# A change to a kernel

A Trainium2 kernel in raw Bass. Each change is traced through the code before it is run; then its result is given, and at the end why.

## The inputs

From the reference program:

~~~python
D_MODEL = 1024
BATCH = 1
SEQ = 512
DEPTH = 2
CHUNK = 64
CONV_W = 4
BR_W = 512
N_BRANCH = 3
DN_HEADS = 4
DN_DK = 128
DN_DV = 128
LRU_W = BR_W
LRU_BLOCKS = 8
LRU_BLK = LRU_W // LRU_BLOCKS
LRU_C = 8.0
LA_HEADS = 8
LA_HD = 64
LA_PAST = 8
LA_BAND = (LA_PAST + 1) * CHUNK
REL_CLIP = 128
MEM_LEN = 256
XA_HEADS = 4
XA_HD = D_MODEL // XA_HEADS
D_FF = 2816
ALPHA = (2 * DEPTH) ** 0.25
BETA = (8 * DEPTH) ** -0.25
LN_EPS = 1e-5
NORM_EPS = 1e-6
NEG_INF = -1e30
SPLITS = (DN_HEADS * DN_DK, DN_HEADS * DN_DK, DN_HEADS * DN_DV, DN_HEADS * DN_DV,
          DN_HEADS, DN_HEADS, LRU_W, LRU_W, LA_HEADS * LA_HD, LA_HEADS * LA_HD,
          LA_HEADS * LA_HD, N_BRANCH * D_MODEL)
N_IN = sum(SPLITS)
kernel_name = "hybrid_deltanet_rglru_chunkattn_deepnorm"
~~~

The reference program's inputs, by name, type and shape:

~~~text
x: float32 [1, 512, 1024]
mem: float32 [1, 256, 1024]
ln_g: float32 [2, 4, 1024]
ln_b: float32 [2, 4, 1024]
ffn_w12: float32 [2, 2, 1024, 5632]
ffn_w3: float32 [2, 2, 2816, 1024]
mix_w_in: float32 [2, 1024, 7688]
dn_conv_w: float32 [2, 4, 1536]
dn_a_log: float32 [2, 4]
dn_dt_bias: float32 [2, 4]
dn_norm_w: float32 [2, 128]
lru_conv_w: float32 [2, 4, 512]
lru_conv_b: float32 [2, 512]
lru_gate_w: float32 [2, 2, 8, 64, 64]
lru_gate_b: float32 [2, 2, 512]
lru_lambda: float32 [2, 512]
la_rel_bias: float32 [2, 8, 257]
w_branch: float32 [2, 3, 512, 1024]
mix_w_out: float32 [2, 1024, 1024]
xa_wq: float32 [2, 1024, 1024]
xa_wkv: float32 [2, 1024, 2048]
xa_wo: float32 [2, 1024, 1024]
~~~

## The kernel

This version passes the check below. Parts that the changes do not touch are left out, as marked.

~~~python
from contextlib import ExitStack
import numpy as np
import concourse.bass as bass
# ... lines 4 to 9 stand in the diff
P = 128
DEPTH = 2
SEQ = 512
# ... lines 13 to 19 left out
HA = 8
# ... lines 21 to 24 left out
HN = 4
CH = SEQ // P
# ... lines 27 to 34 left out
LEVELS = 7
# ... lines 36 to 44 left out
def mixer_tiles():
    tiles, unit = [], 0
    def add(kind, a, b, at=0, ends=True):
# ... lines 48 to 84 left out
FILL_LRU = 12
# ... lines 86 to 94 stand in the diff
FILL_END = PARTS_TO[INDEX["gate", 0, 1]]
def filled_before(h, step):
    at = DN_PE.index((h, step))
    return min(FILL_END, 4 * PARTS[0] + FILL_LRU + sum(parts_before(*x) for x in DN_PE[:at + 1]))
def parts_before(h, step):
    return FILL_AHEAD.get((h, step), FILL.get(step, 0) if (h, step) in CORE else 0)
# ... lines 101 to 112 left out
P_LCW = P_CW + HN * 12
P_LCB = P_LCW + KB * 4
# ... lines 115 to 124 left out
X_VALUES_OUT = 2
# ... lines 126 to 133 stand in the diff
def tokens(half):
# ... lines 135 to 159 left out
class StepSignal:
    def __init__(self, handle, steps, start=0):
        self.sem, self.steps, self.next, self.start = handle, steps, 0, start
# ... lines 163 to 168 left out
    def done(self, ins, *step):
        assert self.steps[self.next % len(self.steps)] == step, (step, self.steps[self.next % len(self.steps)])
        self.next += 1
        return ins.then_inc(self.sem, 1)
class Chain:
    def __init__(self, eng, handle):
        self.eng, self.sem, self.n = eng, handle, 0
    def link(self, ins):
        self.n += 1
        ins.then_inc(self.sem, 1)
        self.eng.wait_ge(self.sem, self.n)
def delta_steps(ahead, beside, core, tail, end):
    steps = [x for s in range(LEVELS) for x in beside(s, 0, -1)] + ahead(0)
    for h in range(HN):
        steps += core(h, lambda s: beside(s, h + 1, h - 1))
        steps += tail(h, ahead(h + 1))
    return steps + end(HN - 1)
def only(h, *steps):
    return [(h, x) for x in steps] if 0 <= h < HN else []
def pe_beside(s, n, p):
    return {1: only(n, "decay_rows"), 4: only(p, "rms_cols") + only(n, "norm_cols"), 5: only(n, "k_spread"),
            6: only(n, "q_spread")}.get(s, [])
# ... lines 191 to 203 stand in the diff
def act_tail(h, ahead):
    return only(h, "w") + only(h - 1, "y_hi") + ahead + only(h, "o", "o_sq")
# ... lines 206 to 230 stand in the diff
                  | {4 * p + 21 + n: ("g_arg", p, n) for p in range(KB) for n in range(2)}
# ... lines 232 to 237 left out
LRU_ACT += [(f"q{p}",) for p in range(KB)] + [(f"y_hi{p}",) for p in range(KB)]
# ... lines 239 to 245 stand in the diff
        def sb(name, shape, dt=F32, scope=ctx):
            return scope.enter_context(nc.sbuf_tensor(name, shape, dt))
# ... lines 248 to 250 left out
        raw = sb("raw", [P, SLOTS, UNIT])
# ... lines 252 to 257 stand in the diff
        y_sum = sb("y_sum", [P, SEQ])
# ... lines 259 to 270 left out
        with ExitStack() as mix:
# ... lines 272 to 301 left out
            with ExitStack() as dn:
                yah = sb("yah", [P, KB, SEQ], F32R, dn)
                yal = sb("yal", [P, KB, SEQ], F32R, dn)
                with ExitStack() as heads:
                    dt_ = sb("decay", [P, CH, P], F32, heads)
                    mt = sb("mt", [P, CH, P], F32, heads)
                    qk = sb("qk", [P, CH, P], F32, heads)
                    kg = sb("kg", [P, CH, P], F32, heads)
                    kd = sb("kd", [P, CH, P], F32, heads)
# ... lines 311 to 335 left out
        tt = tmp[3].rearrange("p (c m) -> p c m", c=CH)
# ... lines 337 to 345 stand in the diff
        ext_stored, bias_loaded, mem_loaded, out_stored = sem("ext_stored"), sem("bias_loaded"), sem("mem_loaded"), sem("out_stored")
# ... lines 347 to 372 left out
        turned, turned_out = Signal(sem("turned"), HA * CH), Signal(sem("turned_out"), HA * CH)
# ... lines 374 to 382 left out
        dn_pe, dn_act, dn_dve = (StepSignal(sem(n), steps) for n, steps in (("dn_pe", DN_PE), ("dn_act", DN_ACT), ("dn_dve", DN_DVE)))
# ... lines 384 to 392 left out
        aux = ctx.enter_context(nc.psum_tensor("aux", [P, 4, SEQ], F32))
        B4, B5, B6, B7 = (aux[:, n, :] for n in range(4))
# ... lines 395 to 404 left out
        def tiles(bank):
            bank = bank[:, :]
            return bank.rearrange("p (c m) -> p c m", c=CH)
# ... lines 408 to 413 left out
        def _(sp):
            x_rows = xT.rearrange("(k p) t -> p k t", p=P)
            for s in range(SLOTS):
                sp.dma_start(raw[:, s, :], stream[s]).then_inc(unit_loaded[s], 16)
                if 1 <= s < 3:
                    sp.dma_start(xf[:, :, tokens(s - 1)], x_rows[:, :, tokens(s - 1)]).then_inc(x_loaded[s - 1], 16)
            with sp.Fori(1, ROUNDS) as i:
                for s in range(SLOTS):
                    sp.wait_ge(unit_split, i * SLOTS + (s - SLOTS + 1))
                    sp.dma_start(raw[:, s, :], stream[i * SLOTS + s]).then_inc(unit_loaded[s], 16)
# ... lines 424 to 428 left out
            sp.wait_ge(out_stored, 2 * KD * 16)
# ... lines 430 to 435 stand in the diff
            pool.memset(eps_l2[:, :], 4 * NORM_EPS).then_inc(consts_set, 1)
            pool.memset(eps_0[:, :], 0.0).then_inc(consts_set, 1)
            pool.memset(rms_w[:, :], 4.0 / P).then_inc(consts_set, 1)
            def low(s):
                pool.tensor_tensor(wl[:, s, :], raw[:, s, :], wh[:, s, :].bitcast(F32), ALU.subtract).then_inc(unit_split, 1)
# ... lines 441 to 453 left out
            for l in range(DEPTH):
# ... lines 455 to 458 left out
                for odd in range(2):
                    pool.memset(aq[head_rows(1 - odd), :, odd, :], 0.0).then_inc(q_padded.sem, 1)
                    pool.wait_ge(q_padded.sem, q_padded.at(l, odd + 1))
# ... lines 462 to 467 left out
        def _(pe):
            def mm(out, w, x, start=True, stop=True):
                return pe.matmul(out, w, x, start=start, stop=stop, skip_group_check=True)
# ... lines 471 to 578 left out
            def split_tiles(l, name, norm, pieces):
                tiles_ = SPLIT[norm]
                for half in range(2):
                    steps = [(d, u, k, at, ready) for d in tiles_ for u, k, at, ready in pieces(d)]
# ... lines 583 to 640 left out
            def attention(l):
# ... lines 642 to 678 left out
                def turn(n):
# ... lines 680 to 725 left out
            def rg_lru(l):
                pe.wait_ge(lru_dve.sem, lru_dve.after(l, f"conv{KB - 1}"))
                pe.wait_ge(mix_par_loaded[0], l * 16 + 16)
                for p in range(KB):
                    if p >= 2:
                        pe.wait_ge(lru_dve.sem, lru_dve.after(l, f"xi{p - 2}"))
                    for g in range(2):
                        mm(aux[:, 2 * (p % 2) + g, :], gate_w[:, g, p, :], lc[:, p, :]).then_inc(lru_gates.sem, 1)
# ... lines 734 to 773 left out
            def delta(l):
                def dve(h, step):
                    pe.wait_ge(dn_dve.sem, dn_dve.after(l, h, step))
                def act(h, step):
                    pe.wait_ge(dn_act.sem, dn_act.after(l, h, step))
                def filled(h, step):
                    fill(l, parts_before(h, step))
# ... lines 781 to 793 left out
                def beside(s, n, p):
                    if s == 1 and n < HN:
                        if n:
                            dve(n - 1, "qk")
                        done(mm(B5, ident[0:HN, n:n + 1].broadcast_to([HN, P]), rows[0:HN, :]), n, "decay_rows")
                    if s == 4:
                        if n < HN:
                            filled(n, "norm_cols")
                            act(n, "exp_g")
                            dve(n, "decay_min")
                        else:
                            dve(n - 1, "qk")
                        if p >= 0:
                            squares_summed(p)
                        if n < HN:
                            act(n, "sq1")
                            columns(0, y_sum[:, :])
                            act(n, "sq0")
                            done(columns(1, sq_sum[:, :]), n, "norm_cols")
                    if s == 5 and n < HN:
                        dve(n - 1, "rate")
                        spread(n, 0, "k_spread")
                    if s == 6 and n < HN:
                        if p >= 0:
                            dve(p, "o_normed")
                        else:
                            dve(n, "k_normed")
                        spread(n, 1, "q_spread")
# ... lines 822 to 830 left out
                def keys_turned(n):
                    filled(n, "k_turned")
                    dve(n, "m")
# ... lines 834 to 843 stand in the diff
                    if h:
# ... lines 845 to 853 left out
                    for c in range(CH):
                        tok = slice(c * P, (c + 1) * P)
                        last = mm(tiles(B5)[:, c, :], dc[:, 1, tok], dc[:, 0, tok])
                    done(last, h, "kq")
                    filled(h, "inv0_turned")
# ... lines 859 to 866 stand in the diff
                            if h + 1 < HN:
                                dve(h + 1, "k_normed")
                            else:
# ... lines 870 to 898 stand in the diff
                    if h + 1 < HN:
                        dve(h + 1, "k_normed")
                        keys_by_keys(h + 1)
                    for c in range(CH):
# ... lines 903 to 918 left out
                        o = tiles(B5)[:, c, :]
# ... lines 920 to 929 stand in the diff
                for c in range(CH):
                    last = mm(B5[:, 2 * CH + c:2 * CH + c + 1], lr[:, HN - 1, c * P:(c + 1) * P], rms_w[:, :])
                dn_pe.done(last, HN - 1, "rms_cols")
                fill(l, parts_before(HN - 1, "o_spread"))
                pe.wait_ge(dn_dve.sem, dn_dve.after(l, HN, "rate"))
# ... lines 935 to 996 left out
            def cross_attention(l):
# ... lines 998 to 1009 left out
                def turn(n):
# ... lines 1011 to 1051 left out
                split_tiles(l, "x_out", 2, lambda d: [(UNIT0["x_out"] + d, k, k, None) for k in range(KD)])
            pe.sem_inc(att_out.sem, 1)
# ... lines 1054 to 1060 stand in the diff
                attention(l)
# ... lines 1062 to 1075 left out
        def _(act):
            chain = Chain(act, act_step)
            def fn(out, in_, func, **kw):
                return act.activation(out, in_, func, **kw)
            def tile_ready(l, name, n):
                act.wait_ge(acc_ready.sem, acc_ready.at(l, TILE0[name] + 1) + n)
            def ffn_inner(l, which):
                up = f"ffn_up{which}"
                with act.Fori(0, KF // 2) as i:
                    for m in range(2):
                        tile_ready(l, up, i * 4 + 2 * m)
                        act.wait_ge(freed_d.sem, freed_d.at(l, FREE_D[up] + 2 * m) + i * 4)
                        fn(tmp[0][:, :], acc[:, 2 * m, :], ACT.Tanh, scale=0.5).then_inc(silu_th.sem, 1)
                        act.wait_ge(freed_d.sem, freed_d.at(l, FREE_D[up] + 2 * m + 2) + i * 4)
                        fn(hh[:, i * 2 + m, :], tmp[2][:, :], ACT.Copy).then_inc(inner_hi.sem, 1)
# ... lines 1091 to 1135 left out
            def attention(l):
# ... lines 1137 to 1146 left out
                for t in range(CH):
                    tile_ready(l, "att_v", t)
                    fn(av[:, t, :], acc[:, t, :], ACT.Copy).then_inc(freed_a.sem, 1)
                act.wait_ge(lam_arg.sem, lam_arg.at(l, 1))
                fn(lam[:, 2, :], lam[:, 1, :], ACT.Exp, scale=-1.0).then_inc(lam_exp.sem, 1)
                act.wait_ge(cols_ready.sem, cols_ready.at(l, 1))
                fn(cols[:, 2, :, :], cols[:, 0, :, :], ACT.Exp).then_inc(cols_exp.sem, 1)
                for m in range(2):
                    act.wait_ge(bias_flipped.sem, bias_flipped.at(l, m + 3))
                    fn(bias[:, 2 * m + 4:2 * m + 6, :], aux[:, m + 2, :].rearrange("p (h k) -> p h k", h=2),
                       ACT.Copy).then_inc(bias_copied_late.sem, 1)
                def turned_copy(n):
                    h, i = divmod(n, CH)
                    act.wait_ge(turned.sem, turned.at(l, n + 1))
                    act.wait_ge(att_out.sem, att_out.at(l, h))
                    fn(pt[:, 0:i + 1, i * P:(i + 1) * P], tiles(aux[:, 2 + n % 2, :])[:, 0:i + 1, :],
                       ACT.Copy).then_inc(turned_out.sem, 1)
                def out_copy(h):
                    act.wait_ge(att_out.sem, att_out.at(l, h + 1))
                    r = head_rows(h)
                    fn(yc_h[r, h // 2, :], acc[r, h % 2, :], ACT.Copy).then_inc(yc_hi.sem, 1)
                for n in range(HA * CH):
# ... lines 1169 to 1171 left out
                    fn(s, s, ACT.Exp, bias=neg_max[:, n:n + 1], accum_out=row_sum[:, n:n + 1]).then_inc(exps.sem, 1)
# ... lines 1173 to 1181 left out
            def lru_beside(l, n):
                step, p = LRU_BESIDE_ACT.get(n, (None, None))
                if step == "x":
                    tile_ready(l, "lru_x", p)
                    fn(lx[:, p, :], acc[:, 2 + p % 2, :], ACT.Copy).then_inc(freed_a.sem, 1)
                elif step == "g_sq":
# ... lines 1188 to 1191 left out
                    fn(lg[:, p, :], acc[:, 2 + p % 2, :], ACT.Copy).then_inc(freed_a.sem, 1)
# ... lines 1193 to 1195 left out
            def rg_lru(l):
                def dve(step):
                    act.wait_ge(lru_dve.sem, lru_dve.after(l, step))
                def own(step):
                    act.wait_ge(lru_act.sem, lru_act.after(l, step))
# ... lines 1201 to 1226 left out
            def delta_rows(l):
                act.wait_ge(row_arg.sem, row_arg.at(l, 1))
                fn(tmp[1][0:HN, :], tmp[0][0:HN, :], ACT.Exp, scale=-1.0)
                fn(nea[0:HN, 0:1], par[0:HN, P_ALOG:P_ALOG + 1], ACT.Exp).then_inc(row_exp.sem, 1)
                fn(rows[32:32 + HN, :], B7[32:32 + HN, :], ACT.Tanh, scale=0.5).then_inc(beta_th.sem, 1)
            def mixer_tile(l, t):
                kind, a, b = MIXER[t][:3]
                tile_ready(l, "mixer", t)
                if kind == "proj":
# ... lines 1236 to 1239 left out
                    fn(dx[:, b, :] if b < 3 else dz[:, a % 2, :], acc[:, t % 4, :], ACT.Copy).then_inc(freed_a.sem, 1)
# ... lines 1241 to 1256 left out
            def delta(l):
                act.wait_ge(cols_exp.sem, cols_exp.at(l, 1))
                def dve(h, step):
                    act.wait_ge(dn_dve.sem, dn_dve.after(l, h, step))
                def pe_(h, step):
                    drain(l, filled_before(h, step))
                    act.wait_ge(dn_pe.sem, dn_pe.after(l, h, step))
# ... lines 1264 to 1272 left out
                def beside(s, n, p):
                    dc, hc = dc2[n % 2], hc2[n % 2]
                    if s == 1 and n < HN:
                        if n:
                            dve(n - 1, "q_dec")
                        pe_(n, "decay_rows")
                        done(fn(eg[:, :], B5, ACT.Exp), n, "exp_g")
# ... lines 1280 to 1290 stand in the diff
                        done(fn(sq_sum[:, :], dc[:, 0, :], ACT.Tanh, scale=0.5), n, "th0")
# ... lines 1292 to 1297 stand in the diff
                        else:
                            pe_(p, "rms_cols")
                        roots(0 if n < HN else 2, 3 if p >= 0 else 2, n - 1)
                        if n < HN:
                            dve(n, "conv2")
                            done(fn(y_sum[:, :], dc[:, 2, :], ACT.Tanh, scale=0.5), n, "th2")
                        if p >= 0:
                            z_tanh(p)
# ... lines 1306 to 1311 left out
                for s in range(LEVELS):
                    beside(s, 0, -1)
                keys_out(0)
                for h in range(HN):
# ... lines 1316 to 1325 stand in the diff
                    if h:
# ... lines 1327 to 1336 left out
            def merge(l):
                def split(d):
                    act.wait_ge(merged.sem, merged.at(l, d + 1))
                    fn(mh[:, d, :], xf[:, d, :], ACT.Copy).then_inc(merged_hi.sem, 1)
# ... lines 1341 to 1347 left out
            def memory_load(l):
                tile_ready(l, "mixer", INDEX["up", 2, KD - 1])
                act.dma_start(mraw[:, :, :], memT.rearrange("(k p) t -> p k t", p=P)).then_inc(mem_loaded, 16)
            def memory_split(l):
                act.wait_ge(mem_loaded, l * 16 + 16)
                fn(meh[:, :, :], mraw[:, :, :], ACT.Copy).then_inc(mem_hi.sem, 1)
            def cross_attention(l):
                def query_out(name, n, d, bank):
                    tile_ready(l, name, n)
                    fn(xq[:, d, :], acc[:, bank, :], ACT.Copy, scale=(DM // HX) ** -0.5).then_inc(freed_a.sem, 1)
                def high(n):
# ... lines 1359 to 1361 left out
                    fn(wh[:, n % SLOTS, :], raw[:, n % SLOTS, :], ACT.Copy).then_inc(hi_by_act, 1)
# ... lines 1363 to 1365 left out
                for n in range(KD):
# ... lines 1367 to 1369 left out
                    fn(xk[:, n, :], acc[:, n % 4, 0:MEM], ACT.Copy).then_inc(freed_a.sem, 1)
# ... lines 1371 to 1377 left out
                def out_copy(h):
                    for m in range(2):
                        act.wait_ge(x_att_out.sem, x_att_out.at(l, 2 * h + m + 1))
                        fn(oh[:, 2 * h + m, :], acc[:, 2 + m, :], ACT.Copy).then_inc(xo_hi.sem, 1)
                for n in range(HX * CH):
# ... lines 1383 to 1391 left out
                    if n == X_VALUES_OUT:
                        for t in range(4):
                            tile_ready(l, "mem_v", t)
                            fn(xv[:, t // 2, (t % 2) * SEQ:(t % 2 + 1) * SEQ], acc[:, t, :], ACT.Copy).then_inc(freed_a.sem, 1)
# ... lines 1396 to 1400 left out
            def mixer_loads(l):
                act.dma_start(gate_w[:, :, :, :], gate_w_d[l]).then_inc(mix_par_loaded[0], 16)
                act.dma_start(ba_w, ba_w_d[l]).then_inc(mix_par_loaded[1], 16)
                act.dma_start(ext[:, P - 1:3 * P - 1], table_d[l][:, 0:2 * P]).then_inc(mix_par_loaded[2], 16)
            act.sem_inc(freed_a.sem, 4)
            for half in range(2):
                act.wait_ge(x_loaded[half], 16)
                for k in range(KD):
                    fn(xh[:, k, tokens(half)], xf[:, k, tokens(half)], ACT.Copy).then_inc(x_hi.sem, 1)
            for l in range(DEPTH):
                drained[0] = KB
                act.wait_ge(x_hi.sem, x_hi.before(l))
                act.dma_start(par[:, :], par_d[l]).then_inc(par_loaded, 16)
# ... lines 1414 to 1417 left out
                act.dma_start(ext_d, ext[:, :]).then_inc(ext_stored, 16)
# ... lines 1419 to 1436 left out
        def _(dve):
            chain = Chain(dve, dve_step)
            link = chain.link
            tt_, ts_, stt_ = dve.tensor_tensor, dve.tensor_scalar, dve.scalar_tensor_tensor
# ... lines 1441 to 1444 left out
            def ffn_inner(l, which):
                up = f"ffn_up{which}"
                with dve.Fori(0, KF // 2) as i:
                    for m in range(2):
                        j = i * 2 + m
                        dve.wait_ge(silu_th.sem, silu_th.at(l, which * KF + 1) + j)
                        stt_(tmp[1][:, :], tmp[0][:, :], 1.0, acc[:, 2 * m, :], ALU.add, ALU.mult).then_inc(freed_d.sem, 1)
# ... lines 1452 to 1603 left out
            def lru_rates(l):
                lam_p = par[:, P_LAM:P_LAM + KB]
                link(ts_(lam[:, 0, :], lam_p, -1.0, None, ALU.mult))
                tt_(lam[:, 1, :], lam[:, 0, :], lam_p, ALU.max).then_inc(lam_arg.sem, 1)
# ... lines 1608 to 1613 left out
            def lru_beside(l, n):
                step, p, part = LRU_BESIDE_DVE.get(n, (None, None, None))
                if step == "conv":
                    dve.wait_ge(freed_a.sem, freed_a.at(l, FREE_A["lru_x"] + p + 1))
                    ins = conv_part(part, lc[:, p, :], lx[:, p, :], lambda tap: col(P_LCW + 4 * p + tap), col(P_LCB + p))
# ... lines 1619 to 1629 left out
            def rg_lru(l):
                def act_(step):
                    dve.wait_ge(lru_act.sem, lru_act.after(l, step))
                done = lru_dve.done
                def own(step):
                    dve.wait_ge(lru_dve.sem, lru_dve.after(l, step))
# ... lines 1636 to 1656 left out
            def delta_rows(l):
# ... lines 1658 to 1662 left out
                tt_(tmp[0][r, :], tmp[0][r, :], row_f, ALU.max).then_inc(row_arg.sem, 1)
# ... lines 1664 to 1675 left out
                dve.tensor_copy(cols[:, 0, :, :], tiles(B6)[:, :, 0:HN]).then_inc(cols_ready.sem, 1)
            drained = [KB]
            def mixer_tile(l, t):
# ... lines 1679 to 1691 left out
                tt_(xf[:, d, :], xf[:, d, :], gate, ALU.add).then_inc((partial if r else merged).sem, 1)
# ... lines 1693 to 1697 left out
            def head_conv(l, n, m):
                dve.wait_ge(freed_a.sem, freed_a.at(l, FREE_A["mixer"] + MIXER_A[INDEX["proj", n, m]]))
                dn_dve.done(conv(dc2[n % 2][:, m, :], dx[:, m, :], lambda tap: col(12 * n + P_CW + 4 * m + tap)), n, f"conv{m}")
            def delta(l):
                def act_(h, step):
                    dve.wait_ge(dn_act.sem, dn_act.after(l, h, step))
                def pe_(h, step):
                    drain(l, filled_before(h, step))
                    dve.wait_ge(dn_pe.sem, dn_pe.after(l, h, step))
                def own(h, step):
                    dve.wait_ge(dn_dve.sem, dn_dve.after(l, h, step))
# ... lines 1709 to 1714 stand in the diff
                    done(stt_(x, th[:, :], 1.0, x, ALU.add, ALU.mult), n, f"silu{m}")
# ... lines 1716 to 1728 left out
                def y_low(p):
                    act_(p, "y_hi")
                    done(low(yal[:, p, :], li[:, p, :], yah[:, p, :]), p, "y_lo")
# ... lines 1732 to 1737 stand in the diff
                            last = ts_(dt_[:, c, :], tiles(B5)[:, c, :], cols[:, 0, c, n:n + 1], 0.0, ALU.subtract, ALU.min)
                        done(last, n, "decay_min")
# ... lines 1740 to 1757 stand in the diff
                        if n < HN:
                            pe_(n, "k_spread")
                            done(tt_(dc[:, 1, :], dc[:, 1, :], B5, ALU.mult), n, "k_normed")
                            silu_of(n, 2)
                            if n == 0:
                                head_conv(l, 1, 1)
                        if p >= 0:
                            z_gated(p)
                    if s == 6:
                        if p >= 0:
                            head_out(p)
                        if n < HN:
                            pe_(n, "q_spread")
                            done(stt_(dc[:, 0, :], dc[:, 0, :], float(P) ** -0.5, B5, ALU.mult, ALU.mult), n, "q_normed")
                def keys_decayed(n):
                    own(n, "decay")
                    pe_(n, "kk")
# ... lines 1775 to 1783 stand in the diff
                        last = ts_(kd[:, c, :], tiles(B4)[:, c, :], hc2[n % 2][:, 1, c:c + 1], None, ALU.mult)
                    done(last, n, "kd")
# ... lines 1786 to 1799 stand in the diff
                    if h + 1 < HN:
                        head_conv(l, h + 1, 1 if h else 0)
# ... lines 1802 to 1817 stand in the diff
                        if c == CH - 1:
                            break
                        pe_(h, f"s{c}")
                        if c == 0:
                            done(dve.tensor_copy(state[:, :], B7[:, 0:P]), h, "s0")
                        else:
# ... lines 1824 to 1830 stand in the diff
                z_gated(HN - 1)
# ... lines 1832 to 1845 left out
            def cross_attention(l):
# ... lines 1847 to 1861 left out
                normalise(HX * CH - 1)
# ... lines 1863 to 1869 stand in the diff
                    low(xl[:, k, tokens(half)], xf[:, k, tokens(half)], xh[:, k, tokens(half)]).then_inc(x_lo.sem, 1)
# ... lines 1871 to 1890 left out
def pack(x, mem, ln_g, ln_b, ffn_w12, ffn_w3, mix_w_in, dn_conv_w, dn_a_log, dn_dt_bias, dn_norm_w, lru_conv_w,
         lru_conv_b, lru_gate_w, lru_gate_b, lru_lambda, la_rel_bias, w_branch, mix_w_out, xa_wq, xa_wkv, xa_wo):
    A = np.asarray
# ... lines 1894 to 1907 left out
    q, kk, v, z, bb, aa, lx_, lg_, aq_, ak_, av_, gl = np.split(
        np.arange(mix_w_in.shape[2]), np.cumsum([BRW] * 4 + [HN] * 2 + [BRW] * 5))
    stream, par, ba, gw = [], [], [], []
    for l in range(DEPTH):
# ... lines 1912 to 1951 left out
        for n in range(2 * KB):
            half = slice(64 * (n % 2), 64 * (n % 2) + 64)
            g[half, :, n // 2, half] = A(lru_gate_w[l])[:, n].transpose(1, 0, 2)
# ... lines 1955 to 1966 stand in the diff
    nc = bacc.Bacc("TRN2", target_bir_lowering=False, num_devices=1)
    arrays = pack(**inputs)
    ins = {n: nc.dram_tensor(n, a.shape, mybir.dt.from_np(a.dtype), kind="ExternalInput").ap() for n, a in arrays.items()}
# ... lines 1970 to 1975 stand in the diff
~~~

## The check

Each version is built for the chip and then run in the instruction-level simulator with its race detector on. The run must end, and the outputs must be finite and agree with the reference within bounds. A version can fail by a data race, a semaphore race, a deadlock, NaN or inf, wrong values, a read of memory that it has not written, or a refusal by the build. The simulator fills memory that was never written with NaN and refuses most reads of bytes that still belong to an earlier tile.

## Change 1, to the kernel above

~~~diff
--- before.py
+++ after.py
@@ -4,6 +4,8 @@
 from concourse import mybir
 F32 = mybir.dt.float32
 F32R = mybir.dt.float32r
+BF16 = mybir.dt.bfloat16
+U16 = mybir.dt.uint16
 ALU = mybir.AluOpType
 ACT = mybir.ActivationFunctionType
 AX = mybir.AxisListType
@@ -86,9 +88,9 @@
 LRU_DRAIN = {0: 20, 1: 24, 3: 28}
 FILL_AHEAD = {(0, "norm_cols"): 10, (0, "k_spread"): 4, (0, "q_spread"): 2, (0, "kk"): 2, (0, "k_turned"): 2,
               (HN - 1, "rms_cols"): 2, (HN - 1, "o_spread"): 2}
-FILL = {"v_turned": 1, "kq": 1, "inv0_turned": 1, "w": 1}
-FILL |= {f"p{s}": 2 if 1 < s < LEVELS - 1 else 1 for s in range(1, LEVELS)}
-FILL |= {f"q{s}": 1 for s in range(1, LEVELS - 1)} | {f"qt{LEVELS - 1}": 1}
+FILL = {"kq": 1, "inv0_turned": 1, "w": 1}
+FILL |= {f"{x}{s}": 1 for x in ("p", "q", "turn") for s in range(1, LEVELS)}
+FILL["turn1"] = 0
 FILL |= {f"{x}{c}": 1 for x in "vo" for c in range(CH)}
 PARTS = [(KB if k[0] == "up" else KD) // PART for k in MIXER]
 PARTS_TO = [sum(PARTS[:t + 1]) for t in range(len(MIXER))]
@@ -126,8 +128,12 @@
 X_QUERY_OUT = {4: 0, 5: 1, 7: 2, 9: 3}
 X_OUT_AHEAD = {9: [(0, 0)], 10: [(0, 1)], 11: [(1, 0)], 12: [(1, 1)], 14: [(0, 2)], 15: [(1, 2)]}
 X_AHEAD = 2
-C_ID, C_CAUSAL, C_FLIP, C_LEVEL = 0, P, 2 * P, 3 * P
-CONST = (3 + LEVELS) * P
+C_ID, C_CAUSAL, C_FLIP = 0, P, 2 * P
+CONST = 3 * P
+M_LEVEL, M_WHICH = 0, LEVELS * P
+MASKS = (2 * LEVELS - 1) * P
+ONE_BF16 = 0x3F80
+PAIRS = CH // 2
 HALF = SEQ // 2
 TILES_OF = {0: "ffn_down0", 1: "mix_out", 2: "x_out", 3: "ffn_down1"}
 SPLIT = {0: (KD - 1,), 1: (KD - 3, KD - 2, KD - 1), 2: (KD - 3, KD - 2, KD - 1), 3: (KD - 1,)}
@@ -191,13 +197,13 @@
 def pe_core(h, beside):
     steps = only(h, "v_turned", "kq", "inv0_turned")
     for s in range(1, LEVELS):
-        steps += (only(h - 1, "o_spread") if s == LEVELS - 1 else []) + only(h, f"p{s}") + beside(s) + (only(h, f"q{s}") if s < LEVELS - 1 else []) + only(h, f"qt{s}")
+        steps += (only(h - 1, "o_spread") if s == LEVELS - 1 else []) + only(h, f"p{s}") + beside(s) + only(h, f"q{s}", f"turn{s}")
     return steps
 def pe_tail(h, ahead):
     return (only(h, "w") + ahead[:1] + only(h, "v0", "o0", "s0", "v1", "o1", "s1") + ahead[1:]
             + only(h, "v2", "o2", "s2", "v3", "o3"))
 def act_beside(s, n, p):
-    return {1: only(n, "exp_g", "th1"), 2: only(n, "decay_exp", "kd_exp", "last_exp", "sq1", "th0"), 3: only(n, "sq0"),
+    return {1: only(n, "exp_g", "th1"), 2: only(n, "sq1", "th0"), 3: only(n, "sq0", "decay_exp", "kd_exp", "last_exp"),
             4: [(n - 1, "std")] + only(n, "th2") + only(p, "z_th")}.get(s, [])
 def act_core(h, beside):
     return only(h, "vk", "inv0") + [x for s in range(1, LEVELS) for x in only(h, f"p{s}") + beside(s)]
@@ -206,25 +212,25 @@
 def dve_ahead(h):
     return only(h + 1, "conv1" if h else "conv0")
 def dve_beside(s, n, p):
-    return {1: only(n, "g_last", "decay_min", "kd_arg", "silu1") + (only(n, "conv0") if n > 1 else []),
-            2: only(n, "decay", "silu0") + (only(n, "conv2") if n else []),
-            4: [(n - 1, "rate")] + (only(0, "conv2") if n == 0 else []),
+    return {1: only(n, "silu1") + (only(n, "conv0") if n > 1 else []),
+            2: only(n, "g_last", "decay_min", "kd_arg", "silu0"),
+            3: only(n, "conv2") if n else [],
+            4: [(n - 1, "rate")] + only(n, "decay") + (only(0, "conv2") if n == 0 else []),
             5: only(n, "k_normed", "silu2") + (only(1, "conv1") if n == 0 else []) + only(p, "z_gate"),
             6: only(p, "o_normed", "y") + only(n, "q_normed")}.get(s, [])
-DVE_LATE = (1, 2, 4)
 def dve_core(h, beside):
-    steps = only(h, "t0", "c1", "qk", "q_dec") + dve_ahead(h)
+    steps = only(h, "t0", "y1", "c1", "x1", "qk", "q_dec") + dve_ahead(h)
     for s in range(1, LEVELS):
-        steps += only(h, f"c{s + 1}") if s < LEVELS - 1 else []
-        steps += (beside(s) if s not in DVE_LATE else []) + (only(h, f"n{s}") if s < LEVELS - 1 else []) + only(h, f"t{s}")
-        steps += beside(s) if s in DVE_LATE else []
+        last = s == LEVELS - 1
+        steps += only(h, f"n{s}", "odd", "even") if last else only(h, f"c{s + 1}", f"n{s}", f"x{s + 1}", f"y{s + 1}")
+        steps += beside(s)
     return steps
 def dve_tail(h, ahead):
     return (only(h, "v0", "s0") + ahead[:1] + only(h - 1, "y_lo") + only(h, "v1", "s1") + ahead[1:2] + only(h, "v2", "s2")
             + ahead[2:] + only(h, "v3"))
-DN_PE = delta_steps(lambda n: only(n, "kk", "k_turned"), pe_beside, pe_core, pe_tail, lambda p: only(p, "rms_cols", "o_spread"))
+DN_PE = delta_steps(lambda n: only(n, "kk", "k_turned", "m_turned"), pe_beside, pe_core, pe_tail, lambda p: only(p, "rms_cols", "o_spread"))
 DN_ACT = delta_steps(lambda n: only(n, "kg"), act_beside, act_core, act_tail, lambda p: [(HN, "std")] + only(p, "z_th", "y_hi"))
-DN_DVE = only(0, "conv1", "conv0") + delta_steps(lambda n: only(n, "m", "c0", "kd"), dve_beside, dve_core, dve_tail,
+DN_DVE = only(0, "conv1", "conv0") + delta_steps(lambda n: only(n, "m", "mix", "c0", "kd"), dve_beside, dve_core, dve_tail,
                      lambda p: [(HN, "rate")] + only(p, "z_gate", "o_normed", "y", "y_lo"))
 CORE = {x for h in range(HN) for x in pe_core(h, lambda s: []) + pe_tail(h, [])}
 LRU_BESIDE_DVE = ({4 * p + 5 + n: ("conv", p, n) for p in range(KB) for n in range(4)}
@@ -239,7 +245,7 @@
 LRU_DVE = [(f"conv{p}",) for p in range(KB)] + [(f"{x}{p}",) for p in range(KB) for x in ("g_arg", "g_gate")]
 LRU_DVE += [(f"{x}{p}",) for p in range(KB) for x in ("q", "xi")]
 LRU_DVE += [(x,) for p in range(KB) for x in ([f"h{p}", f"y{p}"] + ([f"y_lo{p - 1}"] if p else []))] + [(f"y_lo{KB - 1}",)]
-def trunk(nc, xT, memT, stream, par_d, ba_w_d, gate_w_d, table_d, const_d, ext_d, outT):
+def trunk(nc, xT, memT, stream, par_d, ba_w_d, gate_w_d, table_d, const_d, masks_d, ext_d, outT):
     with ExitStack() as ctx:
         def sem(name):
             return ctx.enter_context(nc.semaphore(name))
@@ -252,6 +258,8 @@
         wh = sb("wh", [P, SLOTS, UNIT], F32R)
         wl = sb("wl", [P, SLOTS, UNIT], F32R)
         const = sb("const", [P, CONST])
+        mask_bits = sb("mask_bits", [P, MASKS], U16)
+        sb("mask_fill", [P, 64])
         par = sb("par", [P, PAR])
         sb("par_fill", [P, 40])
         tmp = [sb(f"tmp{n}", [P, SEQ]) for n in range(4)]
@@ -337,9 +345,18 @@
         ident = const[:, C_ID:C_ID + P]
         flip = const[:, C_FLIP:C_FLIP + P]
         causal = const[:, C_CAUSAL:C_CAUSAL + P]
+        masks = mask_bits[:, :].bitcast(BF16)
+        def halves(t):
+            return [t[:, n * PAIRS * P:(n + 1) * PAIRS * P].rearrange("p (a m) -> p a m", a=PAIRS) for n in range(2)]
+        n_mix, x_mix = halves(tmp[0])
+        c_mix, y_mix = halves(tmp[1])
+        p_mix, t_mix = halves(tmp[2])
         def level_mask(s):
-            m = const[:, C_LEVEL + s * P:C_LEVEL + (s + 1) * P]
-            return m.rearrange("p (a b) -> p a b", a=1).broadcast_to([P, CH, P])
+            m = masks[:, M_LEVEL + s * P:M_LEVEL + (s + 1) * P]
+            return m.rearrange("p (a b) -> p a b", a=1).broadcast_to([P, PAIRS, P])
+        def which_mask(s):
+            m = masks[:, M_WHICH + (s - 1) * P:M_WHICH + s * P]
+            return m.rearrange("p (a b) -> p a b", a=1).broadcast_to([P, PAIRS, P])
         x_loaded = [sem(f"x_loaded{n}") for n in range(2)]
         const_loaded, par_loaded = sem("const_loaded"), sem("par_loaded")
         mix_par_loaded = [sem(f"mix_par_loaded{n}") for n in range(3)]
@@ -430,6 +447,7 @@
         @block.gpsimd
         def _(pool):
             pool.dma_start(const[:, :], const_d).then_inc(const_loaded, 16)
+            pool.dma_start(mask_bits[:, :], masks_d).then_inc(const_loaded, 16)
             pool.memset(ones[:, :], 1.0).then_inc(consts_set, 1)
             pool.memset(mean_w[:, :], 1.0 / DM).then_inc(consts_set, 1)
             pool.memset(eps_rms[:, :], NORM_EPS).then_inc(consts_set, 1)
@@ -834,10 +852,17 @@
                     for c in range(CH):
                         last = pe.transpose(tiles(B4)[:, c, :], dc2[n % 2][:, 1, c * P:(c + 1) * P], ident)
                     done(last, n, "k_turned")
+                def system_turned(n):
+                    if n:
+                        dve(n - 1, "s1")
+                    for a in range(PAIRS):
+                        last = pe.transpose(tiles(B7)[:, 1 + a, :], mt[:, PAIRS + a, :], ident)
+                    done(last, n, "m_turned")
                 for s in range(LEVELS):
                     beside(s, 0, -1)
                 keys_by_keys(0)
                 keys_turned(0)
+                system_turned(0)
                 for h in range(HN):
                     dc, hc = dc2[h % 2], hc2[h % 2]
                     filled(h, "v_turned")
@@ -859,8 +884,8 @@
                     dve(h, "t0")
                     act(h, "kg")
                     dve(h, "kd")
-                    for c in range(CH):
-                        last = pe.transpose(tiles(B4)[:, c, :], tt[:, c, :], ident)
+                    for a in range(PAIRS):
+                        last = pe.transpose(tiles(B4)[:, a, :], t_mix[:, a, :], ident)
                     done(last, h, "inv0_turned")
                     for s in range(1, LEVELS):
                         if s == LEVELS - 1 and h:
@@ -870,29 +895,26 @@
                                 dve(h, "rate")
                             spread(h - 1, 2, "o_spread")
                         filled(h, f"p{s}")
-                        dve(h, f"c{s}")
-                        act(h, "inv0" if s == 1 else f"p{s - 1}")
-                        if s > 1:
-                            dve(h, f"n{s - 1}")
-                        for c in range(CH):
-                            last = mm(tiles(B4)[:, c, :], tiles(tmp[1])[:, c, :], tiles(tmp[0])[:, c, :])
+                        dve(h, f"x{s}")
+                        for a in range(PAIRS):
+                            last = mm(tiles(B4)[:, a, :], c_mix[:, a, :], x_mix[:, a, :])
                         done(last, h, f"p{s}")
                         beside(s, h + 1, h - 1)
-                        filled(h, f"q{s}" if s < LEVELS - 1 else f"qt{s}")
+                        filled(h, f"q{s}")
                         act(h, f"p{s}")
+                        dve(h, f"y{s}")
+                        for a in range(PAIRS):
+                            last = mm(tiles(B7)[:, a, :], y_mix[:, a, :], p_mix[:, a, :])
+                        done(last, h, f"q{s}")
+                        filled(h, f"turn{s}")
                         if s == 1:
                             act(h, "vk")
-                        else:
-                            dve(h, f"t{s - 1}")
-                        if s < LEVELS - 1:
-                            for c in range(CH):
-                                last = mm(tiles(B7)[:, c, :], tt[:, c, :], tiles(tmp[2])[:, c, :])
-                            done(last, h, f"q{s}")
-                        for c in range(CH):
-                            last = mm(tiles(B6)[:, c, :], tiles(tmp[2])[:, c, :], tt[:, c, :])
-                        done(last, h, f"qt{s}")
+                        dve(h, f"n{s}")
+                        for a in range(PAIRS):
+                            last = pe.transpose(tiles(B6)[:, a, :], n_mix[:, a, :], ident)
+                        done(last, h, f"turn{s}")
                     filled(h, "w")
-                    dve(h, f"t{LEVELS - 1}")
+                    dve(h, "even")
                     for c in range(CH):
                         last = mm(tiles(B4)[:, c, :], kg[:, c, :], tt[:, c, :])
                     done(last, h, "w")
@@ -920,10 +942,13 @@
                         if c:
                             mm(o, state[:, :], dc[:, 0, c * P:(c + 1) * P], True, False)
                         done(mm(o, vn[:, :], qk[:, c, :], c == 0, True), h, f"o{c}")
+                        if c == 2 and h + 1 < HN:
+                            dve(h + 1, "mix")
                         if c < CH - 1:
                             done(mm(B7[:, 0:P], kd[:, c, :], vn[:, :]), h, f"s{c}")
                         if c == 1 and h + 1 < HN:
                             keys_turned(h + 1)
+                            system_turned(h + 1)
             def delta_end(l):
                 fill(l, parts_before(HN - 1, "rms_cols"))
                 pe.wait_ge(dn_act.sem, dn_act.after(l, HN - 1, "o_sq"))
@@ -1054,7 +1079,7 @@
             pe.sem_inc(x_att_out.sem, 1)
             pe.sem_inc(unit_begun, 1)
             pe.wait_ge(consts_set, 6)
-            pe.wait_ge(const_loaded, 16)
+            pe.wait_ge(const_loaded, 32)
             for l in range(DEPTH):
                 mixer_at[0] = 0
                 ffn(l, 0, 0)
@@ -1280,11 +1305,6 @@
                         dve(n, "conv1")
                         done(fn(y_sum[:, :], dc[:, 1, :], ACT.Tanh, scale=0.5), n, "th1")
                     if s == 2 and n < HN:
-                        dve(n, "decay_min")
-                        done(fn(dt_[:, :, :], dt_[:, :, :], ACT.Exp), n, "decay_exp")
-                        dve(n, "kd_arg")
-                        done(fn(hc[:, 1, :], hc[:, 1, :], ACT.Exp), n, "kd_exp")
-                        done(fn(hc[:, 0, :], hc[:, 0, :], ACT.Exp), n, "last_exp")
                         dve(n, "silu1")
                         done(fn(y_sum[:, :], dc[:, 1, :], ACT.Square), n, "sq1")
                         dve(n, "conv0")
@@ -1292,6 +1312,11 @@
                     if s == 3 and n < HN:
                         dve(n, "silu0")
                         done(fn(sq_sum[:, :], dc[:, 0, :], ACT.Square), n, "sq0")
+                        dve(n, "decay_min")
+                        done(fn(dt_[:, :, :], dt_[:, :, :], ACT.Exp), n, "decay_exp")
+                        dve(n, "kd_arg")
+                        done(fn(hc[:, 1, :], hc[:, 1, :], ACT.Exp), n, "kd_exp")
+                        done(fn(hc[:, 0, :], hc[:, 0, :], ACT.Exp), n, "last_exp")
                     if s == 4:
                         if n < HN:
                             pe_(n, "norm_cols")
@@ -1316,10 +1341,10 @@
                     pe_(h, "v_turned")
                     done(fn(vk[:, :, :], tiles(B6), ACT.Copy, scale=0.5), h, "vk")
                     pe_(h, "inv0_turned")
-                    done(fn(tmp[0][:, :], B4, ACT.Copy), h, "inv0")
+                    done(fn(n_mix, tiles(B4)[:, 0:PAIRS, :], ACT.Copy), h, "inv0")
                     for s in range(1, LEVELS):
                         pe_(h, f"p{s}")
-                        done(fn(tmp[2][:, :], B4, ACT.Copy), h, f"p{s}")
+                        done(fn(p_mix, tiles(B4)[:, 0:PAIRS, :], ACT.Copy), h, f"p{s}")
                         beside(s, h + 1, h - 1)
                     pe_(h, "w")
                     done(fn(tmp[2][:, :], B4, ACT.Copy, scale=-1.0), h, "w")
@@ -1709,6 +1734,8 @@
                 done = dn_dve.done
                 def wide(x):
                     return x.rearrange("p (a b) -> p a b", a=1).broadcast_to([P, CH, P])
+                def wide_pair(x):
+                    return x.rearrange("p (a b) -> p a b", a=1).broadcast_to([P, PAIRS, P])
                 def silu_of(n, m):
                     act_(n, f"th{m}")
                     th, x = (sq_sum, y_sum, y_sum)[m], dc2[n % 2][:, m, :]
@@ -1732,6 +1759,10 @@
                 def beside(s, n, p):
                     dc, hc = dc2[n % 2], hc2[n % 2]
                     if s == 1 and n < HN:
+                        silu_of(n, 1)
+                        if n > 1:
+                            head_conv(l, n, 0)
+                    if s == 2 and n < HN:
                         act_(n, "exp_g")
                         done(dve.tensor_copy(hc[:, 0, :].rearrange("p (c a) -> p c a", a=1), tiles(B5)[:, :, P - 1:P]), n, "g_last")
                         for c in range(CH):
@@ -1740,18 +1771,15 @@
                         own(n, "g_last")
                         done(tt_(hc[:, 1, :].rearrange("p (c a) -> p c a", a=1), hc[:, 0, :].rearrange("p (c a) -> p c a", a=1),
                                  cols[:, 0, :, n:n + 1], ALU.subtract), n, "kd_arg")
-                        silu_of(n, 1)
-                        if n > 1:
-                            head_conv(l, n, 0)
-                    if s == 2 and n < HN:
-                        act_(n, "decay_exp")
-                        done(tt_(dt_[:, :, :], dt_[:, :, :], wide(causal), ALU.mult), n, "decay")
                         silu_of(n, 0)
-                        if n:
-                            head_conv(l, n, 2)
+                    if s == 3 and 0 < n < HN:
+                        head_conv(l, n, 2)
                     if s == 4:
                         drain(l, filled_before(n, "norm_cols") if n < HN else filled_before(p, "rms_cols"))
                         inverse_roots(0 if n < HN else 2, 3 if p >= 0 else 2, n - 1)
+                        if n < HN:
+                            act_(n, "decay_exp")
+                            done(tt_(dt_[:, :, :], dt_[:, :, :], wide(causal), ALU.mult), n, "decay")
                         if n == 0:
                             head_conv(l, 0, 2)
                     if s == 5:
@@ -1775,9 +1803,12 @@
                     for c in range(CH):
                         last = stt_(mt[:, c, :], tiles(B4)[:, c, :], cols[:, 1, c, n:n + 1], dt_[:, c, :], ALU.mult, ALU.mult)
                     done(last, n, "m")
+                def systems_mixed(n):
+                    pe_(n, "m_turned")
+                    done(tt_(mt[:, 0:PAIRS, :], mt[:, 0:PAIRS, :], tiles(B7)[:, 1:1 + PAIRS, :], ALU.add), n, "mix")
                 def level_0(n):
-                    own(n, "m")
-                    done(tt_(tiles(tmp[1]), mt[:, :, :], level_mask(0), ALU.mult), n, "c0")
+                    own(n, "mix")
+                    done(tt_(c_mix, mt[:, 0:PAIRS, :], level_mask(0), ALU.mult), n, "c0")
                 def keys_last(n):
                     act_(n, "kg")
                     for c in range(CH):
@@ -1786,14 +1817,18 @@
                 for s in range(LEVELS):
                     beside(s, 0, -1)
                 keys_decayed(0)
+                systems_mixed(0)
                 level_0(0)
                 keys_last(0)
                 for h in range(HN):
                     dc, hc = dc2[h % 2], hc2[h % 2]
                     own(h, "c0")
-                    done(tt_(tt[:, :, :], wide(ident), tiles(tmp[1]), ALU.subtract), h, "t0")
+                    done(tt_(t_mix, wide_pair(ident), c_mix, ALU.subtract), h, "t0")
                     own(h, "t0")
-                    done(tt_(tiles(tmp[1]), mt[:, :, :], level_mask(1), ALU.mult), h, "c1")
+                    done(tt_(y_mix, t_mix, which_mask(1), ALU.mult), h, "y1")
+                    done(tt_(c_mix, mt[:, 0:PAIRS, :], level_mask(1), ALU.mult), h, "c1")
+                    act_(h, "inv0")
+                    done(tt_(x_mix, n_mix, which_mask(1), ALU.mult), h, "x1")
                     pe_(h, "kq")
                     done(tt_(qk[:, :, :], tiles(B5), dt_[:, :, :], ALU.mult), h, "qk")
                     done(tt_(dc[:, 0, :], dc[:, 0, :], eg[:, :], ALU.mult), h, "q_dec")
@@ -1802,16 +1837,20 @@
                     for s in range(1, LEVELS):
                         if s < LEVELS - 1:
                             pe_(h, f"p{s}")
-                            done(tt_(tiles(tmp[1]), mt[:, :, :], level_mask(s + 1), ALU.mult), h, f"c{s + 1}")
-                        if s not in DVE_LATE:
-                            beside(s, h + 1, h - 1)
+                            done(tt_(c_mix, mt[:, 0:PAIRS, :], level_mask(s + 1), ALU.mult), h, f"c{s + 1}")
+                        pe_(h, f"q{s}")
+                        done(tt_(n_mix, n_mix, tiles(B7)[:, 0:PAIRS, :], ALU.subtract), h, f"n{s}")
+                        own(h, f"n{s}")
+                        turned = tiles(B6)[:, 0:PAIRS, :]
                         if s < LEVELS - 1:
-                            pe_(h, f"q{s}")
-                            done(tt_(tmp[0][:, :], tmp[0][:, :], B7, ALU.subtract), h, f"n{s}")
-                        pe_(h, f"qt{s}")
-                        done(tt_(tt[:, :, :], tt[:, :, :], tiles(B6), ALU.subtract), h, f"t{s}")
-                        if s in DVE_LATE:
-                            beside(s, h + 1, h - 1)
+                            done(tt_(x_mix, n_mix, which_mask(s + 1), ALU.mult), h, f"x{s + 1}")
+                            pe_(h, f"turn{s}")
+                            done(tt_(y_mix, turned, which_mask(s + 1), ALU.mult), h, f"y{s + 1}")
+                        else:
+                            done(tt_(tt[:, PAIRS:CH, :], n_mix, wide_pair(causal), ALU.mult), h, "odd")
+                            pe_(h, f"turn{s}")
+                            done(tt_(tt[:, 0:PAIRS, :], turned, wide_pair(causal), ALU.mult), h, "even")
+                        beside(s, h + 1, h - 1)
                     for c in range(CH):
                         pe_(h, f"v{c}")
                         done(ts_(vn[:, :], B6[:, 0:P], cols[:, 1, c, h:h + 1], None, ALU.mult), h, f"v{c}")
@@ -1824,7 +1863,9 @@
                             act_(h, "last_exp")
                             done(stt_(state[:, :], state[:, :], hc[:, 0, c:c + 1], B7[:, 0:P], ALU.mult, ALU.add), h, f"s{c}")
                         if h + 1 < HN:
-                            (keys_decayed, level_0, keys_last)[c](h + 1)
+                            (keys_decayed, systems_mixed, level_0)[c](h + 1)
+                            if c == 2:
+                                keys_last(h + 1)
                         if c == 0 and h:
                             y_low(h - 1)
                 inverse_roots(2, 3, HN)
@@ -1863,7 +1904,7 @@
                 out_low(HX - 1)
             dve.sem_inc(freed_d.sem, 4)
             dve.wait_ge(consts_set, 6)
-            dve.wait_ge(const_loaded, 16)
+            dve.wait_ge(const_loaded, 32)
             for half in range(2):
                 for k in range(KD):
                     dve.wait_ge(x_hi.sem, half * KD + k + 1)
@@ -1955,12 +1996,12 @@
         gw.append(g)
     i = np.arange(P)
     const = [np.eye(P), i[:, None] <= i[None, :], np.eye(P)[::-1]]
-    for s in range(LEVELS):
-        b = 1 << s
-        const.append((i[:, None] // b % 2 == 0) & (i[None, :] // b == i[:, None] // b + 1))
+    masks = [i[None, :] >> s == (i[:, None] >> s) ^ 1 for s in range(LEVELS)]
+    masks += [np.where((i >> s)[:, None] % 2, i[:, None] <= i[None, :], i[:, None] >= i[None, :]) for s in range(1, LEVELS)]
     return {"in_xT": np.ascontiguousarray(A(x)[0].T), "in_memT": np.ascontiguousarray(A(mem)[0].T),
             "in_stream": np.concatenate(stream, 0), "in_par": np.stack(par), "in_ba_w": np.stack(ba),
-            "in_gate_w": np.stack(gw), "in_table": A(la_rel_bias), "in_const": np.concatenate(const, 1).astype(np.float32)}
+            "in_gate_w": np.stack(gw), "in_table": A(la_rel_bias), "in_const": np.concatenate(const, 1).astype(np.float32),
+            "in_masks": (np.concatenate(masks, 1) * ONE_BF16).astype(np.uint16)}
 def kernel(**inputs):
     import concourse.bacc as bacc
     from concourse.bass_utils import run_bass_kernel_spmd
@@ -1970,6 +2011,6 @@
     ext_d = nc.dram_tensor("rel_scratch", (HA, 3 * P - 1), F32).ap()
     out = nc.dram_tensor("out_xT", (DM, SEQ), F32, kind="ExternalOutput").ap()
     trunk(nc, ins["in_xT"], ins["in_memT"], ins["in_stream"], ins["in_par"], ins["in_ba_w"], ins["in_gate_w"],
-          ins["in_table"], ins["in_const"], ext_d, out)
+          ins["in_table"], ins["in_const"], ins["in_masks"], ext_d, out)
     got = run_bass_kernel_spmd(nc, [arrays], core_ids=[0]).results[0]["out_xT"]
     return np.ascontiguousarray(got.T)[None]
~~~

### Trace

1. Hunks in order.
- Dtypes BF16 and U16 are added.
- `FILL` gets new keys (`turn{s}`, `q6`); `v_turned` leaves.
- `CONST` shrinks to 3·P; `MASKS`, `PAIRS` = 2 appear.
- The lists `pe_core`, `act_beside`, `dve_beside`, `dve_core`, `DN_PE`, `DN_DVE` change: `m_turned`, `mix`, `x`, `y`, `turn`, `odd`, `even` are new, and `DVE_LATE` goes.
- `mask_bits` and `mask_fill` are new SBUF tensors; tmp[0..2] split into `n_mix/x_mix`, `c_mix/y_mix`, `p_mix/t_mix`.
- A second DMA increments `const_loaded`, now awaited at 32.
- PE: `system_turned` writes B7 blocks 1 and 2; the level loop runs over 2 pairs on B4, B7, B6; a wait on `mix` precedes `s2`.
- ACT: the decay steps move from level 2 to level 3; the copies narrow to half a bank.
- DVE: moved decay steps, `systems_mixed`, and `beside` always at the end of a level.
- `pack` and `kernel` supply `in_masks`.

2. Fill totals. Old per head: 4 single keys + p (1+2·4+1 = 10) + q (5) + qt6 (1) + v/o (8) = 28. New: 3 singles + 18 − 1 (`turn1` is 0) + 8 = 28. Every nonzero key has a `filled` call among the printed lines or the untouched v/o code. The tile total is unchanged, so `FILL_END` still fits.

3. Space. Removed from `const`: 7·128·4 = 3584 bytes per partition. Added: 13·128·2 = 3328, plus `mask_fill` 64·4 = 256, which makes 3584. No growth.

4. New masks. `masks` holds 7 level and 6 which matrices, 13·128 columns, matching `MASKS`. Values 0 or 0x3F80 as uint16, viewed as bf16, are 0.0 or 1.0. The DMA copies uint16 to uint16, so there is no cast. Who orders the first read? `dve.wait_ge(const_loaded, 32)`. Two DMAs share the semaphore, but 32 is the full sum, so an early partial count cannot satisfy it; the Trainium skill's DMA page warns only about thresholds below the combined total. Closed.

5. Do the `StepSignal` assertions match? PE: core p, beside, q, turn; tail w, kk, v0 … s1, k_turned, m_turned, v2 … matches `keys_turned(h + 1)` and `system_turned(h + 1)` after `s1`. ACT: level 2 `sq1, th0`, level 3 `sq0, decay_exp, kd_exp, last_exp` matches. DVE: t0, y1, c1, x1, qk, q_dec, conv; level 1 c2, n1, x2, y2, beside; level 6 n6, odd, even, beside; tail m | y_lo, mix, c0, kd. All match, so the builder's assertion is quiet.

6. Bank B7. `system_turned(h+1)` waits on `dve(n - 1, "s1")`, so the DVE read of `B7[:, 0:P]` is over before PE writes the bank. `s2` then waits for `dve(h + 1, "mix")`, so the DVE read of blocks 1 and 2 is over too. For `q1`, the wait on `y1` lies behind the mix in DVE's list. Closed by those waits.

7. Buffers tmp. `c2` overwrites `c_mix` after `pe_(h, "p1")`, the last PE read. `x2` overwrites `x_mix` after q1, which follows p1. `y2` overwrites `y_mix` after `turn1`, which follows q1. `n_mix` is rewritten by `n2` after q2, while `turn1`'s read of it is behind `pe_(h, "turn1")`. `p_mix` is rewritten by ACT only after PE's `p2`, behind q1 in PE order. `t_mix` is rewritten next in the w copy, after `even`. No race appears here.

8. Moved decay steps. DVE `g_last` and `decay_min` read B5 at level 2; does PE overwrite B5 first? The next writer is `norm_cols` at level 4, with `dve(n, "decay_min")` and `act(n, "exp_g")` still before it. ACT `decay_exp` at level 3 waits on `decay_min` from DVE level 2; DVE `decay` at level 4 waits on `decay_exp`. Forward only.

9. Now the position of `beside` against PE, level by level. PE runs p{s}, `beside(s)`, q{s}, turn{s}. DVE runs c{s+1} after p{s}, then `pe_(h, f"q{s}")`, n{s}, x, `turn{s}`, y, and only then `beside(s, h + 1, h - 1)`. So a PE `beside(s)` must not depend on any step that DVE performs in its own `beside(s)`, since PE has not yet issued q{s}.
- Level 1: PE `decay_rows` waits for `qk`, done before the loop. Closed.
- Level 4: PE waits for `decay_min` (DVE level 2) and ACT `sq0`, `sq1`. `sq0` needs `silu0`, DVE level 2. Closed.
- Level 5: PE waits `dve(n - 1, "rate")`, which DVE does in its level 4 beside, after `y5`, needing only turn4, issued by PE before p5. Closed.
- Start of level 6: `o_spread` waits for `k_normed` of h+1, DVE level 5 beside, needing q5 and turn5, both issued earlier. Closed.

10. Level 6. PE's `beside(6, n, p)` holds `if p >= 0: dve(p, "o_normed")` before `spread(n, 1, "q_spread")`. Trip h = 0: p = −1, so the other arm `dve(n, "k_normed")` runs; k_normed of head 1 came at DVE level 5. PE goes on to q6 and turn6, and DVE reaches `q_normed`. Passes.

11. Trip h = 1: n = 2 < HN, p = 0. PE issues p6, calls `beside(6, 2, 0)` and waits on `dn_dve.after(l, 0, "o_normed")`. Where does DVE signal it? Only in `head_out(p)`, reached from `if s == 6: if p >= 0: head_out(p)`; `dve_beside` lists 6 as `only(p, "o_normed", "y") + only(n, "q_normed")`. In the new loop that call follows `pe_(h, f"q{s}")` with s = 6: the order is q6 wait, `n6`, `odd`, `turn6` wait, `even`, beside. In the list, `dve_core` puts `o_normed` after `even` as well, so the count awaited includes those steps.

12. Could anything else release it? PE issues q6 only after `beside(s, h + 1, h - 1)` returns, and its queue is in program order, so q6 stands behind the semaphore wait. DVE is the only incrementer of `dn_dve` and is stopped at the wait for q6. The removed code ran `if s not in DVE_LATE: beside(...)` before any qt6 wait, with 6 outside (1, 2, 4), so `o_normed` used to precede `qt6`; the removal of that branch opens the cycle. No fill part or ACT step lies on an alternative path.

13. Later places. h = 2 repeats the cycle with p = 1. At h = 3, n = HN, the PE `s == 6 and n < HN` arm is skipped. Nothing printed fails before h = 1 of layer 0.

14. Forecast: the banks, buffers and masks appear ordered, and the lists match. PE waits for `o_normed` before q6 while DVE waits for q6 before `o_normed`, in head 1, on every schedule. The run should stop there.

Verdict before the run: it deadlocks (chance of passing: 3 in 100).

### Result

The version deadlocked.

~~~text
DeadlockException: Deadlock detected!
simulate(): machine quiescent with 41 timeline(s) still parked — deadlock:
  core 0 I-14165: parked on SemWait { wait: SyncWait { sync_type: semaphore, id: 121, ant_name: Some("acc_ready"), wait_mode: sem_ge_imm, wait_value: Some(100), wait_reg: None }, receive_overhead_ns: 4 }
  core 0 I-17278: parked on SemWait { wait: SyncWait { sync_type: semaphore, id: 173, ant_name: Some("dn_pe"), wait_mode: sem_ge_imm, wait_value: Some(73), wait_reg: None }, receive_overhead_ns: 7 }
  core 0 I-20543: parked on SemWait { wait: SyncWait { sync_type: semaphore, id: 116, ant_name: Some("unit_split"), wait_mode: sem_ge_reg, wait_value: None, wait_reg: Some("SP_tmp_63") }, receive_overhead_ns: 0 }
  core 0 I-257: parked on SemWait { wait: SyncWait { sync_type: semaphore, id: 117, ant_name: Some("unit_begun"), wait_mode: sem_ge_reg, wait_value: None, wait_reg: Some("Pool_tmp_233") }, receive_overhead_ns: 8 }
[cut]
~~~

## Trying a fix

Steps 11 and 12 found it. Counting `DN_PE`, `dn_pe` 73 (I-17278) is head 1's `q6` in layer 0, DVE's wait; `acc_ready`, `unit_split` and `unit_begun` likely follow; the list is cut. DVE must signal level 6's `o_normed` before awaiting `q6`; `DN_DVE` must match.

~~~diff
--- before.py
+++ after.py
@@ -223,6 +223,5 @@
     for s in range(1, LEVELS):
         last = s == LEVELS - 1
-        steps += only(h, f"n{s}", "odd", "even") if last else only(h, f"c{s + 1}", f"n{s}", f"x{s + 1}", f"y{s + 1}")
-        steps += beside(s)
+        steps += beside(s) + only(h, f"n{s}", "odd", "even") if last else only(h, f"c{s + 1}", f"n{s}", f"x{s + 1}", f"y{s + 1}") + beside(s)
     return steps
 def dve_tail(h, ahead):
@@ -1839,4 +1838,6 @@
                             pe_(h, f"p{s}")
                             done(tt_(c_mix, mt[:, 0:PAIRS, :], level_mask(s + 1), ALU.mult), h, f"c{s + 1}")
+                        else:
+                            beside(s, h + 1, h - 1)
                         pe_(h, f"q{s}")
                         done(tt_(n_mix, n_mix, tiles(B7)[:, 0:PAIRS, :], ALU.subtract), h, f"n{s}")
@@ -1847,9 +1848,9 @@
                             pe_(h, f"turn{s}")
                             done(tt_(y_mix, turned, which_mask(s + 1), ALU.mult), h, f"y{s + 1}")
+                            beside(s, h + 1, h - 1)
                         else:
                             done(tt_(tt[:, PAIRS:CH, :], n_mix, wide_pair(causal), ALU.mult), h, "odd")
                             pe_(h, f"turn{s}")
                             done(tt_(tt[:, 0:PAIRS, :], turned, wide_pair(causal), ALU.mult), h, "even")
-                        beside(s, h + 1, h - 1)
                     for c in range(CH):
                         pe_(h, f"v{c}")
~~~

At level 6 DVE now needs only `o_spread` and `q_spread`, both issued by PE before `q6`, so `o_normed` releases PE and the cycle is gone. Levels 1 to 5 keep their order, and list and code move together, so the assertion should hold. The risks are a hidden race in head 1 or later, a fill tile drained too late in a left-out part, or wrong values, which no run has yet reached. The printed buffer orders and the paired inverse look sound. Chance of passing: 87 in 100.

The patched version passed the check.

The pass confirms that the cycle at level 6 is gone and that nothing the check catches lay behind it; the patched version was not run on a chip. The patch cures the fault. It gives up the change's late `beside` at level 6: `n6`, `odd` and `even` now follow the side work. The forecast's "needs only `o_spread` and `q_spread`" guesses at the left-out body of `head_out`. No other printed place needs mending.

## Why change 1 failed

The deciding rule comes from the code: two in-order programs must not each wait for a signal that the other sends only behind its own wait. Before the change, DVE's `beside` at level 6 stood ahead of its wait for `qt6`, since 6 was not in `DVE_LATE`, and that order protected these lines. A chip would hang too (not run); the Trainium skill's page on hangs names unsatisfiable semaphore waits as a cause.

The trace in hindsight. The forecast was right. Steps 11 and 12 decided it. The printed messages show DVE's half of the cycle, the wait for `dn_pe` 73; PE's wait on `dn_dve` is not among the printed lines and is read from the code.

Recounted, these hold: 28 fill parts per head before and after, 3584 bytes removed and added, 7 + 6 masks, and step 10's free pass for head 0.

Step 2 rests on left-out `filled` calls for the v and o steps, and also for `kq`, whose call is not among the printed lines although the step names only the v/o code as unprinted. Step 8 takes `norm_cols` as the next B5 writer without the body of `squares_summed`, which is left out; `rms_cols` stands before it in the list, and the quoted waits stand ahead of both. Step 9's "needing only turn4" for `rate` is too narrow: DVE first runs `drain(l, filled_before(n, "norm_cols"))`, and the body of `inverse_roots` is left out. PE issues that fill and `norm_cols` at level 4, before `p5`, so level 5 stays closed as far as the printed lines show.

The patched version keeps the masks, the narrowed buffers and the use of B7, and its pass found no fault in them.

To carry over. When side work is moved behind a wait in one engine's loop, list which of its signals the other engine awaits before issuing what that wait needs, and run the first head where the previous head's index is no longer negative.
